# A change to a kernel

A Trainium2 kernel in Tile. Each change is traced through the code before it is run; then its result is given, and at the end why.

## The inputs

From the reference program:

~~~python
D_MODEL = 1024
BATCH = 1
SEQ = 256
DEPTH = 2
HEAD_DIM = 64
ROPE_THETA = 10000.0
RMS_EPS = 1e-6
QBLK = 128
NEG_INF = -1e30
GRID_W = 64
NA_HEADS = 8
NA_ROWS = 8
NA_COLS = 16
NA_WIDTH = NA_HEADS * HEAD_DIM
MLA_HEADS = 8
MLA_Q_RANK = 256
MLA_KV_RANK = 128
MLA_NOPE = 64
MLA_ROPE = 32
MLA_V = 64
DIL_PAIRS = ((128, 1), (512, 4), (2048, 16))
DIL_GROUPS = len(DIL_PAIRS)
DIL_HEADS = D_MODEL // HEAD_DIM
D_FF = 4 * D_MODEL
N_EVEN = (DEPTH + 1) // 2
N_ODD = DEPTH // 2
EVEN_IN = 3 * NA_WIDTH + MLA_Q_RANK + MLA_KV_RANK + MLA_ROPE
EVEN_MIX = NA_WIDTH + MLA_HEADS * MLA_V
ODD_IN = DIL_GROUPS * 3 * DIL_HEADS * HEAD_DIM
ODD_MIX = DIL_HEADS * HEAD_DIM
kernel_name = "hybrid_na_mla_dilated_encoder"
_drawn_inputs = setup_inputs
def setup_inputs(seed: int = 0) -> dict:
    key = jax.random.key(seed)
    ks = jax.random.split(key, 16)
    f32 = jnp.float32
    def nrm(k, shape, scale):
        return jax.random.normal(k, shape, f32) * scale
    return {
        "x": nrm(ks[0], (BATCH, SEQ, D_MODEL), 1.0),
        "norm_mix": 1.0 + nrm(ks[1], (DEPTH, D_MODEL), 0.1),
        "norm_mlp": 1.0 + nrm(ks[2], (DEPTH, D_MODEL), 0.1),
        "norm_final": 1.0 + nrm(ks[3], (D_MODEL,), 0.1),
        "ev_w_in": nrm(ks[4], (N_EVEN, D_MODEL, EVEN_IN), D_MODEL ** -0.5),
        "ev_rpb": nrm(ks[5], (N_EVEN, NA_HEADS, 2 * NA_ROWS - 1, 2 * NA_COLS - 1), 0.5),
        "ev_q_norm": 1.0 + nrm(ks[6], (N_EVEN, MLA_Q_RANK), 0.1),
        "ev_w_uq": nrm(ks[7], (N_EVEN, MLA_Q_RANK, MLA_HEADS * (MLA_NOPE + MLA_ROPE)), MLA_Q_RANK ** -0.5),
        "ev_kv_norm": 1.0 + nrm(ks[8], (N_EVEN, MLA_KV_RANK), 0.1),
        "ev_w_ukv": nrm(ks[9], (N_EVEN, MLA_KV_RANK, MLA_HEADS * (MLA_NOPE + MLA_V)), MLA_KV_RANK ** -0.5),
        "ev_w_o": nrm(ks[10], (N_EVEN, EVEN_MIX, D_MODEL), EVEN_MIX ** -0.5),
        "od_w_in": nrm(ks[11], (N_ODD, D_MODEL, ODD_IN), D_MODEL ** -0.5),
        "od_w_o": nrm(ks[12], (N_ODD, ODD_MIX, D_MODEL), ODD_MIX ** -0.5),
        "mlp_w1": nrm(ks[13], (DEPTH, D_MODEL, D_FF), D_MODEL ** -0.5),
        "mlp_w2": nrm(ks[14], (DEPTH, D_FF, D_MODEL), D_FF ** -0.5),
    }
def setup_inputs(seed=0):
    import zlib
    import numpy as np
    out = dict(_drawn_inputs(seed))
    spreads = {}
    factors = {'ev_q_norm': 5.2, 'ev_kv_norm': 3.392}
    for name, (base, spread) in spreads.items():
        noise = np.random.default_rng([zlib.crc32(name.encode()), seed]).standard_normal(out[name].shape)
        drawn = base * np.exp(spread * noise) if base else spread * noise
        out[name] = __import__('jax').numpy.asarray(drawn.astype(out[name].dtype))
    for name, factor in factors.items():
        out[name] = (out[name] * factor).astype(out[name].dtype)
    return out
~~~

## The kernel

This version passes the check below.

~~~python
from contextlib import ExitStack
import numpy as np
import concourse.bass as bass
import concourse.tile as tile
from concourse import mybir
from concourse.masks import make_identity
from concourse._compat import with_exitstack
F32 = mybir.dt.float32
F32R = mybir.dt.float32r
AF = mybir.ActivationFunctionType
ALU = mybir.AluOpType
ENG = mybir.EngineType
PSUM = bass.MemoryType.PSUM
P = 128
D = 1024
KT = D // P
T = 256
NT = T // P
HD = 64
GRID_W = 64
NEG = -1e30
EPS = 1e-6
MLA_SCALE = (64 + 32) ** -0.5
WCH = 2048
WBUFS = 3
RAWBUFS = 4
LOAD_AHEAD = 4
SPLIT_AHEAD = 2
WPARTS = 4
NORM_PRIO = 300
@with_exitstack
def trunk(ctx, tc, a, out):
    nc = tc.nc
    const = ctx.enter_context(tc.tile_pool(name="const", bufs=1))
    act = ctx.enter_context(tc.tile_pool(name="act", bufs=1))
    work = ctx.enter_context(tc.tile_pool(name="work", bufs=2))
    wraw = ctx.enter_context(tc.tile_pool(name="wraw", bufs=RAWBUFS))
    wsp = ctx.enter_context(tc.tile_pool(name="wsp", bufs=WBUFS))
    ps = ctx.enter_context(tc.tile_pool(name="ps", bufs=4, space=PSUM))
    def scratch(shape, name):
        n = int(np.prod(shape))
        v = work.tile([P, 512], F32, tag="scratch", name=name, bufs=12)[:, :n]
        if len(shape) == 2:
            v = v.rearrange("p (a b) -> p a b", b=shape[1])
        return v
    def pair_tile(pool, n, name, bufs, tag):
        return pool.tile([P, n, 2, T], F32R, tag=tag, name=name, bufs=bufs)
    def x_pair():
        return pair_tile(act, KT, "xT", 1, "xpair")
    def quarter_pair(name):
        return pair_tile(act, KT // 2, name, 2, "quarter")
    def halves(z):
        return (z[:, 0, :], z[:, 1, :]) if len(z.shape) == 3 else (z[:, :, 0, :], z[:, :, 1, :])
    def bank(tag):
        return ps.tile([P, 512], F32, tag=tag, name=tag)
    x = act.tile([P, KT, T], F32, name="x")
    warm = const.tile([P, 512], mybir.dt.bfloat16, name="warm")
    nc.vector.memset(warm, 0.0)
    idle = bank("acc")
    def keep_warm(n):
        for _ in range(n):
            nc.tensor.matmul(idle, warm[:, 0:P], warm, start=True, stop=True)
    keep_warm(8)
    gains = const.tile([P, 4 * KT], F32, name="gains")
    nc.scalar.dma_start(gains, a["gains"])
    ident = const.tile([P, P], F32, name="ident")
    make_identity(nc, ident)
    mhalf = const.tile([P, 1], F32, name="mhalf")
    nc.gpsimd.memset(mhalf, -0.5)
    table = const.tile([P, 1], F32, name="table")
    nc.scalar.activation(table, mhalf, AF.Copy)
    mean = const.tile([P, P], F32, name="mean")
    nc.gpsimd.memset(mean, 1.0 / D)
    specs = []
    def plan(name, n):
        for j in range(a[name].shape[0]):
            specs.append((a[name][j], n))
    def plan_mlp(layer):
        for j in (0, 1):
            specs.append((a["w1"][layer, j], WCH))
        for j in range(2, 16):
            specs.append((a["w1"][layer, j], WCH))
            specs.append((a["w2"][layer, j - 2], WCH))
        for j in (14, 15):
            specs.append((a["w2"][layer, j], WCH))
    plan("w_c", 4 * 416)
    plan("w_v", 4 * 512)
    plan("w_qk", WCH)
    plan("w_ukv", 1024)
    plan("w_uq", 2 * 768)
    plan("w_oe", 2 * D)
    plan_mlp(0)
    for u in range(8):
        ov = [(a["w_ov"][u, j], 4 * 384) for j in range(2)]
        oqk = [(a["w_oqk"][u, j], WCH) for j in range(3)]
        specs.extend(oqk + ov if u else ov + oqk)
    plan("w_oo", 2 * D)
    plan_mlp(1)
    parts = {}
    state = {"loaded": 0, "split": 0, "used": 0}
    def load_weight(pieces=1, before=lambda i: None):
        j = state["loaded"]
        src, n = specs[j]
        raw = wraw.tile([P, WCH], F32, tag="raw", name="raw")
        for i in range(pieces):
            c = cut(j, i, pieces)
            before(i)
            nc.sync.dma_start(raw[:, c], src[:, c])
        parts[j] = [raw, None, None]
        state["loaded"] = j + 1
    def cut(j, i, n):
        w = specs[j][1] // n
        return slice(i * w, (i + 1) * w)
    def split_piece(eng=None):
        j, i = divmod(state["split"], WPARTS)
        if i == 0:
            parts[j][1:] = (wsp.tile([P, WCH], F32R, tag=n, name=n) for n in ("whi", "wlo"))
        raw, hi, lo = (z[:, cut(j, i, WPARTS)] for z in parts[j])
        state["split"] += 1
        return split(hi, lo, raw, eng)
    def prefetch(loads, splits):
        while state["loaded"] < min(loads, len(specs)):
            load_weight()
        while state["split"] < min(splits, len(specs)) * WPARTS:
            split_piece()
    def weight():
        j = state["used"]
        prefetch(j + 1, j + 1)
        prefetch(j + LOAD_AHEAD, j + SPLIT_AHEAD)
        state["used"] = j + 1
        return parts.pop(j)[1:]
    def split(hi, lo, src, eng=None):
        a = nc.scalar.copy(hi, src).ins
        return a, (eng or nc.vector).tensor_tensor(lo, src, hi.bitcast(F32), op=ALU.subtract).ins
    def mm3(o, sh, sl, mh, ml, first, last):
        nc.tensor.matmul(o, sh, mh, start=first, stop=False)
        nc.tensor.matmul(o, sh, ml, start=False, stop=False)
        nc.tensor.matmul(o, sl, mh, start=False, stop=last)
    def mm2(o, sh, sl, m, first, last):
        both = lambda: nc.tensor.matmul(o, sh, m.rearrange("p v n -> p (v n)"), start=first, stop=last)
        low = lambda: nc.tensor.matmul(o[:, 0:T], sl, m[:, 0, :], start=False, stop=False)
        for step in (low, both) if last else (both, low):
            step()
    def joined(dst, o):
        nc.scalar.copy(dst, o[:, T:2 * T])
        nc.vector.tensor_tensor(dst, dst, o[:, 0:T], op=ALU.add)
    def two_heads(o, qk, ts):
        for n, (a, b) in enumerate(((0, 0), (0, 1), (1, 0))):
            for j in range(2):
                pb = slice(64 * j, 64 * j + 64)
                nc.tensor.matmul(o[j], qk[pb, 0, a, ts], qk[pb, 1, b, :], start=n == 0, stop=n == 2)
    def weave(main, side, lead=0):
        done = 0
        for i, step in enumerate(main):
            step()
            while done < len(side) and done * (len(main) - lead) < (i + 1 - lead) * len(side):
                side[done]()
                done += 1
    def tok(t):
        return slice(t * P, (t + 1) * P)
    def rsqrt(ss, tag):
        r = work.tile([P, 1], F32, tag="rstd" + tag, name="rstd")
        nc.gpsimd.tensor_tensor(r, ss, mhalf, op=ALU.pow)
        return r
    def two(z):
        return z.rearrange("p (f n) -> p f n", f=2)
    def prepare(k, n, xT, ts=slice(0, T)):
        hi, lo, gk = xT[:, k, 0, ts], xT[:, k, 1, ts], gains[:, n * KT + k:n * KT + k + 1]
        return (lambda: nc.scalar.activation(hi, x[:, k, ts], AF.Copy, scale=gk).ins,
                lambda: nc.vector.scalar_tensor_tensor(lo, x[:, k, ts], gk, hi.bitcast(F32), ALU.mult, ALU.subtract).ins)
    def add_squares(b, s):
        q = scratch([2, T], "q") if b else two(s)
        nc.scalar.activation(q, x[:, 2 * b:2 * b + 2, :], AF.Square)
        if b:
            nc.vector.tensor_tensor(two(s), two(s), q, op=ALU.add)
        if b == 3:
            nc.vector.tensor_tensor(s[:, 0:T], s[:, 0:T], s[:, T:2 * T], op=ALU.add)
    def columns(s):
        pr = bank("w")
        for t in range(NT):
            nc.tensor.matmul(pr[:, t:t + 1], s[:, tok(t)], mean[:, 0:1], start=True, stop=True)
        ms = work.tile([P, NT], F32, tag="ms", name="ms")
        nc.vector.tensor_scalar(ms, pr[:, 0:NT], EPS, None, ALU.add)
        return ms
    def rstd(s):
        r = work.tile([P, NT], F32, tag="rstd", name="rstd")
        nc.gpsimd.tensor_tensor(r, columns(s), mhalf.broadcast_to([P, NT]), op=ALU.pow)
        return r
    def inverse_columns(s):
        inv = columns(s)
        nc.vector.reciprocal(inv, inv)
        return inv
    def diagonal(r, t):
        dg = work.tile([P, P], F32, tag="diag", name="diag")
        nc.vector.tensor_scalar(dg, ident, r[:, t:t + 1], float(D), ALU.mult, ALU.mult)
        return dg
    def as_row(dg):
        pr = bank("w")
        for t in range(NT):
            nc.tensor.matmul(pr[:, tok(t)], mean, dg[t], start=True, stop=True)
        return pr[:, 0:T]
    def column(r, t):
        return r[:, t:t + 1]
    def sum_tile():
        return work.tile([P, 2 * T], F32, tag="squares", name="squares", bufs=1)
    def run_all(steps):
        for s in steps:
            s()
    def squares_behind(done):
        s = sum_tile()
        with tc.issue_after(done[0]), tc.issue_after(done[1]):
            for b in range(4):
                add_squares(b, s)
        return s
    def hand_over(accs, last, n):
        xT = x_pair()
        for b in range(4):
            last[b]()
            v, acc = x[:, 2 * b:2 * b + 2, :], two(accs[b])
            with tc.high_priority(NORM_PRIO):
                nc.vector.tensor_tensor(v, acc, v, op=ALU.add)
                for f in zip(*(prepare(k, n, xT) for k in (2 * b, 2 * b + 1))):
                    done = [step() for step in f]
        return xT, squares_behind(done)
    def hand_over_tokens(accs, last, n, inv):
        xT = x_pair()
        for i in range(4):
            t, ks = i // 2, range(4 * (i % 2), 4 * (i % 2) + 4)
            last[i]()
            with tc.high_priority(NORM_PRIO):
                y, pt = scratch([512], "down"), bank("w")
                nc.scalar.activation(y, accs[i], AF.Copy, scale=column(inv, t))
                for b in range(4):
                    nc.tensor.transpose(pt[:, tok(b)], y[:, tok(b)], ident)
                v = x[:, ks[0]:ks[0] + 4, tok(t)]
                nc.vector.tensor_tensor(v, pt.rearrange("p (b n) -> p b n", b=4), v, op=ALU.add)
                for f in zip(*(prepare(k, n, xT, tok(t)) for k in ks)):
                    done = [step() for step in f]
        return xT, squares_behind(done)
    def open_accs():
        return [bank("acc") for _ in range(4)]
    def onto(accs, w, c, m, first, last, fbs):
        for fb in fbs:
            cs = slice(c + fb * P, c + fb * P + P)
            o = accs[fb // 2][:, (fb % 2) * T:(fb % 2) * T + T]
            mm3(o, w[0][:, cs], w[1][:, cs], *halves(m), first and fb % 2 == 0, last and fb % 2 == 1)
    def out_steps(accs, mixed, wo, k):
        def step(fbs):
            if k // 2 not in wo:
                wo[k // 2] = weight()
            onto(accs, wo[k // 2], (k % 2) * D, mixed[k // 4][:, k % 4], k == 0, k == KT - 1, fbs)
        return [lambda fbs=fbs: step(fbs) for fbs in (range(0, 4), range(4, 8))]
    def out_last(accs, mixed, wo):
        def step(b):
            for k in (6, 7):
                if 3 not in wo:
                    wo[3] = weight()
                onto(accs, wo[3], (k % 2) * D, mixed[k // 4][:, k % 4], False, k == KT - 1, (2 * b, 2 * b + 1))
        return [lambda b=b: step(b) for b in range(4)]
    def mlp(mp, xT, invert, tail, make_down, beside=lambda j: None):
        hs = {}
        def up(j):
            w = weight()
            pu = [bank("w") for _ in range(2)]
            ranges = [range(4), range(4, 6), range(6, 8)] if j == 0 else [range(8)]
            for ks in ranges:
                for f in range(2):
                    for k in ks:
                        c = slice(k * 256 + f * P, k * 256 + f * P + P)
                        mm2(pu[f], w[0][:, c], w[1][:, c], xT[:, k], k == 0, k == KT - 1)
            u, h = scratch([2, T], "up"), scratch([2, T], "hsq")
            for f in range(2):
                joined(u[:, f], pu[f])
            nc.vector.scalar_tensor_tensor(h, u, 0.0, u, ALU.max, ALU.mult)
            hs[j] = pair_tile(mp, 2, "h", 4, "h")
            split(*halves(hs[j]), h)
        for j in range(3):
            up(j)
        inv = invert()
        accs = open_accs()
        down = make_down(accs, hs)
        for j in range(tail[0]):
            w = weight()
            for f in range(2):
                down(j, w, f)
            if j + 3 < 16:
                up(j + 3)
            beside(j)
        return accs, hs, inv, {j: weight() for j in tail}
    def mm_tokens(acc, hs, j, w, f, t, c0, c1, first, last):
        c = slice(f * D + c0, f * D + c1)
        mm3(acc, hs[j][:, f, 0, tok(t)], hs[j][:, f, 1, tok(t)], w[0][:, c], w[1][:, c], first, last)
    def make_down(ends):
        def down(accs, hs):
            def step(j, w, f):
                for i in range(4):
                    mm_tokens(accs[i], hs, j, w, f, i // 2, (i % 2) * 512, (i % 2) * 512 + 512, (j, f) == (0, 0), (j, f) == (ends[i], 1))
            return step
        return down
    def mlp_between(mp, xT, s):
        accs, hs, inv, w = mlp(mp, xT, lambda: inverse_columns(s), range(14, 16), make_down([15] * 4))
        def last(i):
            for j in w:
                for f in range(2):
                    mm_tokens(accs[i], hs, j, w[j], f, i // 2, (i % 2) * 512, (i % 2) * 512 + 512, False, (j, f) == (15, 1))
        return accs, [lambda i=i: last(i) for i in range(4)], inv
    def finish(mp, xT, s):
        HALF = [slice(0, 512), slice(512, D)]
        g = mp.tile([P, D], F32, name="gain")
        nc.sync.dma_start(g, a["norm_final"].partition_broadcast(P))
        xt = mp.tile([P, NT, D], F32, name="xt")
        tail = range(13, 16)
        def tokens_first(j):
            if j % 2 == 0 and j < 8:
                t, h = j // 4, j // 2 % 2
                pt = bank("w")
                for k in range(4):
                    nc.tensor.transpose(pt[:, k * P:(k + 1) * P], x[:, 4 * h + k, tok(t)], ident)
                nc.scalar.copy(xt[:, t, HALF[h]], pt)
        accs, hs, inv, w = mlp(mp, xT, lambda: inverse_columns(s), tail, make_down([15] * 3 + [tail[0] - 1]), tokens_first)
        jf = [(j, f) for j in w for f in range(2)]
        for j, f in jf:
            for h in range(2):
                mm_tokens(accs[h], hs, j, w[j], f, 0, h * 512, h * 512 + 512, False, (j, f) == (15, 1))
        def residual(t, cs, acc):
            nc.vector.scalar_tensor_tensor(xt[:, t, cs], acc, column(inv, t), xt[:, t, cs], ALU.mult, ALU.add)
        def square_sum(v, o):
            nc.scalar.activation(scratch([v.shape[-1]], "junk"), v, AF.Square, scale=D ** -0.5, accum_out=o)
        ss = work.tile([P, 4], F32, tag="ssf", name="ss")
        for h, cs in enumerate(HALF):
            residual(0, cs, accs[h])
            square_sum(xt[:, 0, cs], ss[:, h:h + 1])
        nc.vector.tensor_scalar(ss[:, 2:3], ss[:, 0:1], ss[:, 1:2], EPS, ALU.add, ALU.add)
        r = rsqrt(ss[:, 2:3], "x")
        for h, cs in enumerate(HALF):
            y = scratch([512], "y")
            nc.vector.scalar_tensor_tensor(y, xt[:, 0, cs], r, g[:, cs], ALU.mult, ALU.mult)
            nc.sync.dma_start(out[0:P, cs], y)
        ss = work.tile([P, 4], F32, tag="ssf", name="ss")
        xg = [scratch([512], "xg") for _ in range(2)]
        residual(1, HALF[1], accs[3])
        for i, (c0, c1) in enumerate(((0, 512), (512, 768), (768, D))):
            acc = bank("w") if i else accs[2]
            for n, (j, f) in enumerate(jf):
                mm_tokens(acc[:, 0:c1 - c0], hs, j, w[j], f, 1, c0, c1, i > 0 and n == 0, n == len(jf) - 1)
            v = xt[:, 1, c0:c1]
            residual(1, slice(c0, c1), acc[:, 0:c1 - c0])
            if i < 2:
                square_sum(v, ss[:, i:i + 1])
            else:
                nc.vector.tensor_scalar(ss[:, 2:3], ss[:, 0:1], ss[:, 1:2], EPS, ALU.add, ALU.add)
                nc.vector.tensor_tensor_reduce(out=scratch([c1 - c0], "junk"), in0=v, in1=v, op0=ALU.mult, op1=ALU.add,
                                               scale=1.0 / D, scalar=ss[:, 2:3], accum_out=ss[:, 3:4])
            nc.vector.tensor_tensor(xg[c0 // 512][:, c0 % 512:c0 % 512 + c1 - c0], v, g[:, c0:c1], op=ALU.mult)
        r = rsqrt(ss[:, 3:4], "x")
        nc.vector.tensor_scalar(xg[0], xg[0], r, None, ALU.mult)
        nc.sync.dma_start(out[P:T, HALF[0]], xg[0])
        nc.scalar.activation(xg[1], xg[1], AF.Copy, scale=r)
        nc.scalar.dma_start(out[P:T, HALF[1]], xg[1])
    def even(ep):
        xT = x_pair()
        xh, xl = halves(xT)
        for j in range(2):
            load_weight(4, lambda i: nc.sync.dma_start(x[:, 4 * j + i, :], a["x"][:, 4 * j + i, :]))
        load_weight(2)
        load_weight()
        both = ep.tile([P, 2, T], F32, name="both")
        cosr = ep.tile([P, NT, 32], F32, name="cosr")
        sinr = ep.tile([P, NT, 32], F32, name="sinr")
        gc = ep.tile([P, 384], F32, name="gc")
        def small_loads():
            nc.sync.dma_start(cosr, a["cos_r"])
            nc.sync.dma_start(sinr, a["sin_r"])
            nc.sync.dma_start(gc[:, 0:256], a["q_norm"].partition_broadcast(P))
            nc.sync.dma_start(gc[:, 256:384], a["kv_norm"].partition_broadcast(P))
        def rope(dst, src, n, cos, sin, half):
            w = 2 * half
            t1, t2 = scratch([n, w], "r1"), scratch([n, w], "r2")
            nc.vector.tensor_tensor(t1, src, cos.unsqueeze(1).broadcast_to([P, n, w]), op=ALU.mult)
            for lo, hi in ((0, half), (half, w)):
                nc.vector.tensor_tensor(t2[:, :, lo:hi], src[:, :, half - lo:half - lo + half],
                                        sin[:, lo:hi].unsqueeze(1).broadcast_to([P, n, half]), op=ALU.mult)
            nc.vector.tensor_tensor(dst, t1, t2, op=ALU.add)
        cT_h, cT_l = halves(quarter_pair("c"))
        kpe = ep.tile([P, NT, 32], F32, name="kpe")
        vna = ep.tile([P, NT, 512], F32, name="vna")
        def c_product(pc, wc, k, t):
            wh, wl = wc
            ws = slice((k % 4) * 416, (k % 4) * 416 + 416)
            mm3(pc[:, 0:416], xh[:, k, tok(t)], xl[:, k, tok(t)], wh[:, ws], wl[:, ws], k == 0, k == KT - 1)
        def c_tail(t, pc):
            rt = column(r, t)
            cn = scratch([384], "cn")
            for c0, c1, tg in ((0, 256, "q"), (256, 384, "c")):
                n = c1 - c0
                ss = work.tile([P, 1], F32, tag="ss" + tg, name="ss")
                junk = scratch([n], "junk")
                nc.scalar.activation(junk, pc[:, c0:c1], AF.Square, scale=rt, accum_out=ss)
                nc.vector.tensor_scalar(ss, ss, 1.0 / n, EPS, ALU.mult, ALU.add)
                rc = rsqrt(ss, tg)
                nc.vector.tensor_tensor(rc, rc, rt, op=ALU.mult)
                nc.vector.scalar_tensor_tensor(cn[:, c0:c1], pc[:, c0:c1], rc, gc[:, c0:c1], ALU.mult, ALU.mult)
            kp = scratch([32], "kp")
            nc.vector.tensor_scalar(kp, pc[:, 384:416], rt, None, ALU.mult)
            rope(kpe[:, t, :].unsqueeze(1), kp.unsqueeze(1), 1, cosr[:, t, :], sinr[:, t, :], 16)
            def step():
                pt = bank("w")
                for k in range(3):
                    nc.tensor.transpose(pt[:, k * P:(k + 1) * P], cn[:, k * P:(k + 1) * P], ident)
                split(cT_h[:, 0:3, tok(t)], cT_l[:, 0:3, tok(t)], pt[:, 0:384].rearrange("p (k n) -> p k n", k=3))
            return step
        def v_steps(t):
            hold = []
            def step(ks):
                if not hold:
                    hold.append(bank("acc"))
                for k in ks:
                    if t == 0 and k % 4 == 0:
                        wv.append(weight())
                    wh, wl = wv[k // 4]
                    ws = slice((k % 4) * 512, (k % 4) * 512 + 512)
                    mm3(hold[0], xh[:, k, tok(t)], xl[:, k, tok(t)], wh[:, ws], wl[:, ws], k == 0, k == KT - 1)
                return hold[0]
            return step
        def v_out(t, pv):
            nc.scalar.activation(vna[:, t, :], pv, AF.Copy, scale=column(r, t))
        wc, wv = [], []
        pc = [bank("acc") for _ in range(NT)]
        s = sum_tile()
        with tc.manual_schedule(engines={ENG.PE, ENG.Activation, ENG.DVE}):
            for k in range(KT):
                upper, lower = prepare(k, 0, xT)
                upper()
                lower()
                split_piece()
                if k % 4 == 0:
                    wc.append(parts[k // 4][1:])
                for t in range(NT):
                    c_product(pc[t], wc[k // 4], k, t)
                if k % 2:
                    add_squares(k // 2, s)
            state["used"] = 2
            del parts[0], parts[1]
            ins = [split_piece() for _ in range(WPARTS)][-1]
        with tc.issue_after(ins[0]), tc.issue_after(ins[1]):
            with tc.manual_schedule(engines={ENG.PE, ENG.Activation, ENG.DVE}):
                v0, v1 = v_steps(0), v_steps(1)
                v0(range(4))
                small_loads()
                r = rstd(s)
                dg = [diagonal(r, t) for t in range(NT)]
                v1(range(4))
                pv = v0(range(4, KT))
                turn_c = [c_tail(0, pc[0])]
                v_out(0, pv)
                turn_c.append(c_tail(1, pc[1]))
                v_out(1, v1(range(4, KT)))
        qk = {}
        def qk_steps(c):
            hold = {}
            def step(f, half):
                if not hold:
                    hold["w"], hold["q"] = weight(), scratch([2, T], "q32")
                if half == 0:
                    hold["p"] = bank("acc" if c else "w")
                (wh, wl), q32, pq = hold["w"], hold["q"], hold["p"]
                for k in range(4 * half, 4 * half + 4):
                    ws = slice(k * 256 + f * P, k * 256 + f * P + P)
                    mm2(pq, wh[:, ws], wl[:, ws], xT[:, k], k == 0, k == KT - 1)
                if half == 1:
                    joined(q32[:, f], pq)
                if f == 1 and half == 1:
                    qk[c] = pair_tile(ep, 2, "qk", 2, "qk")
                    nc.vector.tensor_tensor(q32, q32, both, op=ALU.mult)
                    split(*halves(qk[c]), q32)
            return [lambda f=f, h=h: step(f, h) for f in range(2) for h in range(2)]
        vml = ep.tile([P, NT, 512], F32, name="vml")
        mT = {}
        def heads_transposed(n, t, h, src):
            pt = bank("w")
            for i in range(4):
                nc.tensor.transpose(pt[0:96, i * P:(i + 1) * P], src[:, i, :], ident)
            hs = slice(4 * h, 4 * h + 4)
            split(*(mT[n][0:96, hs, v, tok(t)] for v in range(2)), pt[0:96].rearrange("p (i n) -> p i n", i=4))
        def uq_steps():
            hold, src = {}, {}
            def gemm(t, h):
                if not hold:
                    hold["w"] = weight()
                    mT["q"] = pair_tile(ep, KT, "mq", 1, "mq")
                wh, wl = hold["w"]
                pq = bank("acc")
                for k in range(2):
                    ws = slice(k * 768 + h * 384, k * 768 + h * 384 + 384)
                    mm3(pq[:, 0:384], cT_h[:, k, tok(t)], cT_l[:, k, tok(t)], wh[:, ws], wl[:, ws], k == 0, k == 1)
                pq4 = pq[:, 0:384].rearrange("p (h d) -> p h d", d=96)
                s = src[t, h] = scratch([4, 96], "qtok")
                nc.scalar.copy(s[:, :, 0:64], pq4[:, :, 0:64])
                rope(s[:, :, 64:96], pq4[:, :, 64:96], 4, cosr[:, t, :], sinr[:, t, :], 16)
            def turn(t, h):
                heads_transposed("q", t, h, src.pop((t, h)))
            th = [(t, h) for t in range(NT) for h in range(2)]
            return [lambda v=v: gemm(*v) for v in th], [lambda v=v: turn(*v) for v in th]
        def ukv_steps():
            hold, src = {}, {}
            def gemm(t, h):
                if not hold:
                    hold["w"] = weight()
                    mT["k"] = pair_tile(ep, KT, "mk", 1, "mk")
                wh, wl = hold["w"]
                pk = bank("acc")
                ws = slice(h * 512, h * 512 + 512)
                mm3(pk, cT_h[:, 2, tok(t)], cT_l[:, 2, tok(t)], wh[:, ws], wl[:, ws], True, True)
                pk4 = pk.rearrange("p (h d) -> p h d", d=128)
                s = src[t, h] = scratch([4, 96], "ktok")
                nc.scalar.copy(s[:, :, 0:64], pk4[:, :, 0:64])
                nc.gpsimd.tensor_copy(s[:, :, 64:96], kpe[:, t, :].unsqueeze(1).broadcast_to([P, 4, 32]))
                nc.vector.tensor_copy(vml[:, t, h * 256:(h + 1) * 256].rearrange("p (h d) -> p h d", d=64), pk4[:, :, 64:128])
            def turn(t, h):
                heads_transposed("k", t, h, src.pop((t, h)))
            th = [(t, h) for t in range(NT) for h in range(2)]
            return [lambda v=v: gemm(*v) for v in th], [lambda v=v: turn(*v) for v in th]
        mixed = [quarter_pair("oa"), None]
        items = [(0, t, hp) for hp in range(4) for t in range(NT)] + [(1, t, hp) for hp in range(4) for t in range(NT)]
        biases, probs, turned = {}, {}, {}
        def load_bias(n):
            if n < 8:
                _, t, hp = items[n]
                biases[n] = ep.tile([P, 2, T], F32, tag="bias", name="bias", bufs=2)
                nc.sync.dma_start(biases[n], a["rpb"][t, hp])
        def scores(n):
            kind, t, hp = items[n]
            load_bias(n + 2)
            sb = [bank("w")[:, 0:T] for _ in range(2)] if kind == 0 else bank("w").rearrange("p (j n) -> p j n", j=2)
            s_of = lambda j: sb[j] if kind == 0 else sb[:, j]
            if kind == 0:
                two_heads(sb, qk[hp], tok(t))
            else:
                for j in range(2):
                    h = 2 * hp + j
                    q, k = (halves(mT[n][0:96, h]) for n in "qk")
                    mm3(sb[:, j], q[0][:, tok(t)], q[1][:, tok(t)], *k, True, True)
            pp, sn = scratch([2, T], "pp"), scratch([2, T], "sn")
            mn, z, rz = (work.tile([P, 2], F32, tag=v, name=v, bufs=3) for v in ("mn", "z", "rz"))
            for j in range(2):
                o = s_of(j)
                if kind == 0:
                    nc.vector.tensor_tensor_reduce(out=sn[:, j], in0=o, in1=biases[n][:, j, :], op0=ALU.add, op1=ALU.min,
                                                   scale=-1.0, scalar=3e38, accum_out=mn[:, j:j + 1])
                else:
                    nc.vector.tensor_scalar(sn[:, j], o, -MLA_SCALE, None, ALU.mult, ALU.min, accum_out=mn[:, j:j + 1])
            for j in range(2):
                nc.scalar.activation(pp[:, j], sn[:, j], AF.Exp, bias=mn[:, j:j + 1], scale=-1.0, accum_out=z[:, j:j + 1])
            nc.vector.reciprocal(rz, z)
            for j in range(2):
                nc.scalar.activation(pp[:, j], pp[:, j], AF.Copy, scale=rz[:, j:j + 1])
            probs[n] = pp
        def turn_probs(n):
            pp = probs.pop(n)
            pt = bank("w")
            for b in range(4):
                nc.tensor.transpose(pt[:, b * P:(b + 1) * P], pp[:, b // 2, (b % 2) * P:(b % 2 + 1) * P], ident)
            turned[n] = scratch([4, P], "pts")
            nc.any.tensor_copy(out=turned[n], in_=pt.rearrange("p (b n) -> p b n", b=4))
        def mix(m):
            kind, _, hp = items[2 * m]
            if mixed[kind] is None:
                mixed[kind] = quarter_pair("ob")
            v = (vna, vml)[kind]
            pvo = bank("acc" if m < 3 else "w")
            for t in range(NT):
                pts = turned.pop(2 * m + t)
                for kk in range(NT):
                    for j in range(2):
                        h = 2 * hp + j
                        nc.tensor.matmul(pvo[64 * j:64 * j + 64, tok(t)], v[:, kk, h * 64:(h + 1) * 64], pts[:, 2 * j + kk, :],
                                         start=kk == 0, stop=kk == NT - 1)
            split(*halves(mixed[kind][:, hp]), pvo[:, 0:T])
        def attention():
            out, last = [], len(items) + 1
            for n in range(last + 1):
                first = [lambda n=n: mix((n - 3) // 2)] if n % 2 and n > 1 else []
                if n < len(items):
                    first.append(lambda n=n: scores(n))
                if first:
                    out.append(lambda f=first: run_all(f))
                if 0 <= n - 1 < len(items):
                    out.append(lambda n=n: turn_probs(n - 1))
                if n == 0:
                    out += [lambda: None] * 2
            return out
        (ug, ut), (kg, kt) = uq_steps(), ukv_steps()
        first = qk_steps(0)
        run_all(first[:1])
        load_bias(0)
        load_bias(1)
        run_all(first[1:3])
        row = as_row(dg)
        nc.scalar.mul(both[:, 0, :], row, HD ** -0.5)
        nc.scalar.copy(both[:, 1, :], row)
        run_all(first[3:])
        turn_c[0]()
        accs, wo = [], {}
        main = [(1.31, f) for c in range(1, 4) for f in qk_steps(c)]
        main.insert(1, (0, turn_c[1]))
        i = lambda t, h: 2 * t + h
        for h in range(2):
            main += [(.65, kg[i(0, h)]), (.98, ug[i(0, h)]), (.43, kt[i(0, h)]), (.65, kg[i(1, h)]), (.43, ut[i(0, h)]),
                     (.98, ug[i(1, h)]), (.43, kt[i(1, h)]), (.43, ut[i(1, h)])]
        main += [(0, lambda: accs.extend(open_accs()))]
        main += [(1.3, f) for k in range(6) for f in out_steps(accs, mixed, wo, k)]
        side = attention()
        at = -5
        total = sum(c for c, _ in main) + at
        done = 0
        for c, f in main:
            f()
            at += c
            while done < len(side) and done * total < at * len(side):
                side[done]()
                done += 1
        return accs, out_last(accs, mixed, wo)
    def odd(op, xT, s):
        xh, xl = halves(xT)
        cosT = op.tile([P, T], F32, name="cosT")
        sinT = op.tile([P, T], F32, name="sinT")
        mask = op.tile([P, NT, 384], F32, name="mask")
        for dst, nm in ((cosT, "cos_f"), (sinT, "sin_f"), (mask, "dil_mask")):
            nc.sync.dma_start(dst, a[nm])
        mixed = [quarter_pair("oa"), quarter_pair("ob")]
        k12 = []
        for i in range(2):
            z = op.tile([P, 2, 4, P], F32, name=f"k12_{i}")
            nc.gpsimd.memset(z, 0.0)
            k12.append(z)
        def unit_tiles(u):
            d = {"k12": k12[u % 2]}
            for n, shape, dt in (("q0", [P, 2, 2, T], F32R), ("q12", [P, 2, T], F32),
                                 ("v0", [P, NT, P], F32), ("v12", [P, 4, P], F32)):
                d[n] = op.tile(shape, dt, tag=n, name=n, bufs=2)
            return d
        def value_steps(d):
            wt, acc = [], {}
            def gemm(i, half):
                if len(wt) <= half:
                    wt.append(weight())
                if half == 0:
                    acc[i] = bank("acc")
                pq = acc[i]
                wh, wl = wt[half]
                for k in range(4):
                    ws = slice(k * 384, k * 384 + 384)
                    kk = 4 * half + k
                    mm3(pq[:, 0:384], xh[:, kk, tok(i)], xl[:, kk, tok(i)], wh[:, ws], wl[:, ws], kk == 0, kk == KT - 1)
            def out(i):
                pq, ri = acc[i], column(r[0], i)
                nc.vector.tensor_scalar(d["v0"][:, i, :], pq[:, 0:P], ri, None, ALU.mult)
                for c in range(2):
                    rows = slice(64 * c, 64 * c + 64)
                    nc.scalar.activation(d["v12"][0:64, 2 * i + c, :], pq[rows, P:2 * P], AF.Copy, scale=ri[rows])
                    nc.scalar.activation(d["v12"][64:P, 2 * i + c, :], pq[rows, 2 * P:3 * P], AF.Copy, scale=ri[rows])
            return [lambda i=i, h=h: gemm(i, h) for i in range(NT) for h in range(2)], [lambda i=i: out(i) for i in range(NT)]
        def qk_steps(d):
            hold = {}
            def gemm(b, f, half):
                if f == 0 and half == 0:
                    hold["w"], hold["s"] = weight(), scratch([2, T], "qk")
                if half == 0:
                    hold["p"] = bank("acc")
                (wh, wl), s, pq = hold["w"], hold["s"], hold["p"]
                for k in range(4 * half, 4 * half + 4):
                    ws = slice((f * KT + k) * P, (f * KT + k + 1) * P)
                    mm2(pq, wh[:, ws], wl[:, ws], xT[:, k], k == 0, k == KT - 1)
                if half == 1:
                    joined(s[:, f], pq)
                if f == 1 and half == 1:
                    rope(b, s)
            def rope(b, s):
                sw, r1 = scratch([2, T], "sw"), scratch([2, T], "r1")
                for r in range(0, P, 64):
                    nc.sync.dma_start(sw[r:r + 32], s[r + 32:r + 64])
                    nc.sync.dma_start(sw[r + 32:r + 64], s[r:r + 32])
                nc.vector.tensor_tensor(r1, s, cosT.unsqueeze(1).broadcast_to([P, 2, T]), op=ALU.mult)
                nc.vector.tensor_tensor(sw, sw, sinT.unsqueeze(1).broadcast_to([P, 2, T]), op=ALU.mult)
                if b == 0:
                    nc.vector.tensor_tensor(r1, r1, sw, op=ALU.add)
                    split(*halves(d["q0"]), r1)
                elif b == 1:
                    nc.vector.tensor_tensor(d["q12"], r1, sw, op=ALU.add)
                else:
                    for r in (0, 64):
                        cut = lambda z: z[r:r + 64].rearrange("p j (c n) -> p j c n", n=64)
                        nc.vector.tensor_tensor(d["k12"][r:r + 64, :, :, r:r + 64], cut(r1), cut(sw), op=ALU.add)
            return [lambda v=(b, f, h): gemm(*v) for b in range(3) for f in range(2) for h in range(2)]
        def all_values(d):
            g, o = value_steps(d)
            return [g[0], lambda: run_all([g[1], o[0]]), g[2], lambda: run_all([g[3], o[1]])]
        turned = {}
        def attention(u, d, other, pause=2):
            probs = {}
            def scores():
                ss = {(i, j): bank("w") for i in range(NT) for j in range(2)}
                for i in range(NT):
                    two_heads([ss[i, j][:, 0:T] for j in range(2)], d["q0"], tok(i))
                for i in range(NT):
                    for j in range(2):
                        for c in range(2):
                            rows = slice(64 * c, 64 * c + 64)
                            nc.tensor.matmul(ss[i, j][rows, T:T + P], d["q12"][:, j, i * P + 64 * c:i * P + 64 * c + 64],
                                             d["k12"][:, j, 2 * i + c, :], start=True, stop=True)
                other()
                for i in range(NT):
                    for j in range(2):
                        sn, pp = scratch([384], "sn"), scratch([384], "pp")
                        mn, z, rz = (work.tile([P, 1], F32, tag=v, name=v, bufs=4) for v in ("dmn", "dz", "drz"))
                        nc.vector.tensor_tensor_reduce(out=sn, in0=ss[i, j][:, 0:384], in1=mask[:, i, :], op0=ALU.add, op1=ALU.min,
                                                       scale=-(HD ** -0.5), scalar=3e38, accum_out=mn)
                        nc.scalar.activation(pp, sn, AF.Exp, bias=mn, scale=-1.0, accum_out=z)
                        nc.vector.reciprocal(rz, z)
                        nc.scalar.activation(pp, pp, AF.Copy, scale=rz)
                        probs[i, j] = pp
            def turn(i, j):
                pp = probs.pop((i, j))
                pt = bank("w")
                for b in range(3):
                    nc.tensor.transpose(pt[:, b * P:(b + 1) * P], pp[:, b * P:(b + 1) * P], ident)
                pts = turned[u, i, j] = op.tile([P, 3, P], F32, tag="pts", name="pts", bufs=6)
                nc.any.tensor_copy(out=pts, in_=pt[:, 0:384].rearrange("p (b n) -> p b n", b=3))
            wait = lambda: None
            return [scores] + [wait] * pause + [f for i in range(NT) for j in range(2) for f in (lambda i=i, j=j: turn(i, j), wait)]
        def mix(u, d, out_tag):
            pvo = bank(out_tag)
            for i in range(NT):
                pts = [turned.pop((u, i, j)) for j in range(2)]
                at = i * P
                for kk in range(NT):
                    for j in range(2):
                        cs = slice(64 * j, 64 * j + 64)
                        nc.tensor.matmul(pvo[cs, tok(i)], d["v0"][:, kk, cs], pts[j][:, kk, :], start=kk == 0, stop=False)
                for c in range(2):
                    qs = slice(64 * c, 64 * c + 64)
                    for j in range(2):
                        cs = slice(64 * j, 64 * j + 64)
                        nc.tensor.matmul(pvo[cs, at + 64 * c:at + 64 * c + 64], d["v12"][:, 2 * i + c, cs], pts[j][:, 2, qs],
                                         start=False, stop=c == 1)
            split(*halves(mixed[u // 4][:, u % 4]), pvo[:, 0:T])
        d, nd = unit_tiles(0), unit_tiles(1)
        v0, v_out = value_steps(d)
        run_all(v0)
        r = [rstd(s)]
        dg = [diagonal(r[0], t) for t in range(NT)]
        run_all(v_out)
        first = qk_steps(d)
        run_all(first[:2])
        row = as_row(dg)
        for z in (cosT, sinT):
            nc.vector.tensor_tensor(z, z, row, op=ALU.mult)
        run_all(first[2:])
        weave(qk_steps(nd) + all_values(nd), attention(0, d, lambda: None, 3), 3)
        for u in range(2, 8):
            pd, d, nd = d, nd, unit_tiles(u)
            side = attention(u - 1, d, lambda: mix(u - 2, pd, "acc"))
            weave(qk_steps(nd) + all_values(nd), side + [lambda: mix(6, d, "acc")] if u == 7 else side)
        accs, wo = open_accs(), {}
        side = attention(7, nd, lambda: None) + [lambda: mix(7, nd, "w")]
        weave([f for k in range(6) for f in out_steps(accs, mixed, wo, k)], side)
        return accs, out_last(accs, mixed, wo)
    def phase(name, fn, *args):
        with tc.tile_pool(name=name, bufs=1, reuse_waits="tile") as pool:
            return fn(pool, *args)
    accs, last = phase("even", even)
    xT, s = hand_over(accs, last, 1)
    accs, last, scale = phase("mlp0", mlp_between, xT, s)
    xT, s = hand_over_tokens(accs, last, 2, scale)
    accs, last = phase("odd", odd, xT, s)
    xT, s = hand_over(accs, last, 3)
    phase("mlp1", finish, xT, s)
def _tables(dim, order):
    inv = (np.float32(1.0) / (np.float32(10000.0) ** (np.arange(0, dim, 2, dtype=np.float32) / np.float32(dim)))).astype(np.float32)
    ang = (order.astype(np.float32)[:, None] * inv[None, :]).astype(np.float64)
    c, s = np.cos(ang).astype(np.float32), np.sin(ang).astype(np.float32)
    c, s = np.concatenate([c, c], 1), np.concatenate([-s, s], 1)
    lay = lambda z: np.ascontiguousarray(z.reshape(NT, P, dim).transpose(1, 0, 2))
    return lay(c), lay(s)
def _order():
    nat = np.arange(T)
    order = np.empty(T, np.int64)
    order[64 * (nat % 4) + 16 * ((nat // 4) % 4) + nat // 16] = nat
    return order
ORDER = _order()
def _constants():
    con = {}
    con["cos_r"], con["sin_r"] = _tables(32, ORDER)
    con["cos_f"], con["sin_f"] = (np.ascontiguousarray(np.tile(z.transpose(1, 0, 2).reshape(T, HD).T, (2, 1)))
                                  for z in _tables(HD, ORDER))
    q = ORDER.reshape(NT, P)
    own = ORDER.reshape(4, 64).repeat(64, axis=0).reshape(NT, P, 64)
    ok0 = np.abs(q[:, :, None] - ORDER[None, None, :]) <= 64
    d = q[:, :, None] - own
    ok1 = (d % 4 == 0) & (np.abs(d) <= 256)
    ok2 = (d % 16 == 0) & (np.abs(d) <= 1024)
    m = np.where(np.concatenate([ok0, ok1, ok2], 2), 0.0, NEG).astype(np.float32)
    con["dil_mask"] = np.ascontiguousarray(m.transpose(1, 0, 2))
    return con
def _layout(i):
    f = np.ascontiguousarray
    w = i["ev_w_in"][0]
    d = {"x": f(i["x"][0][ORDER].T.reshape(KT, P, T).transpose(1, 0, 2))}
    d["w_c"] = f(w[:, 1536:].reshape(2, 4, P, 416).transpose(0, 2, 1, 3).reshape(2, P, -1))
    d["w_qk"] = f(w[:, :1024].reshape(KT, P, 2, 4, P).transpose(3, 1, 0, 2, 4).reshape(4, P, -1))
    d["w_v"] = f(w[:, 1024:1536].reshape(2, 4, P, 512).transpose(0, 2, 1, 3).reshape(2, P, -1))
    d["w_uq"] = f(i["ev_w_uq"][0].reshape(1, 2, P, 768).transpose(0, 2, 1, 3).reshape(1, P, -1))
    d["w_ukv"] = f(i["ev_w_ukv"][0].reshape(1, P, 1024))
    d["w_oe"] = f(i["ev_w_o"][0].reshape(4, 2, P, D).transpose(0, 2, 1, 3).reshape(4, P, -1))
    d["w_oo"] = f(i["od_w_o"][0].reshape(4, 2, P, D).transpose(0, 2, 1, 3).reshape(4, P, -1))
    wo = i["od_w_in"][0].reshape(D, 3, 3, 8, 2, HD)
    cols = [(0, 0, 0), (0, 0, 1), (0, 1, 0), (0, 1, 1), (1, 0, 0), (2, 0, 0),
            (1, 0, 1), (2, 0, 1), (1, 1, 0), (2, 1, 0), (1, 1, 1), (2, 1, 1)]
    qk = np.stack([wo[:, g, s, :, j] for g, s, j in cols], 2).reshape(KT, P, 8, 3, 2, P)
    d["w_oqk"] = f(qk.transpose(2, 3, 1, 4, 0, 5).reshape(8, 3, P, WCH))
    d["w_ov"] = f(wo[:, :, 2].reshape(2, 4, P, 3, 8, P).transpose(4, 0, 2, 1, 3, 5).reshape(8, 2, P, 4 * 384))
    d["w1"] = f(i["mlp_w1"].reshape(2, KT, P, 16, 256).transpose(0, 3, 2, 1, 4).reshape(2, 16, P, WCH))
    d["w2"] = f(i["mlp_w2"].reshape(2, 16, 2, P, D).transpose(0, 1, 3, 2, 4).reshape(2, 16, P, WCH))
    r, c = np.arange(T) // GRID_W, np.arange(T) % GRID_W
    start = np.clip(c - 8, 0, GRID_W - 16)
    inside = (c[None, :] >= start[:, None]) & (c[None, :] < start[:, None] + 16)
    at_q, at_k = np.nonzero(inside)
    rp = np.full((8, T, T), NEG, np.float32)
    rp[:, at_q, at_k] = i["ev_rpb"][0][:, r[at_k] - r[at_q] + 7, c[at_k] - c[at_q] + 15]
    rp = rp[:, ORDER][:, :, ORDER]
    d["rpb"] = f(rp.reshape(4, 2, NT, P, T).transpose(2, 0, 3, 1, 4))
    d["q_norm"], d["kv_norm"] = f(i["ev_q_norm"][0]), f(i["ev_kv_norm"][0])
    d["norm_final"] = f(i["norm_final"])
    gains = np.stack([i["norm_mix"], i["norm_mlp"]], 1).reshape(4 * KT, P)
    d["gains"] = f(gains.T)
    return d
def kernel(**inputs):
    import concourse.bacc as bacc
    from concourse.bass_utils import run_bass_kernel_spmd as run
    arrays = _layout({k: np.asarray(v) for k, v in inputs.items()})
    arrays.update(_constants())
    nc = bacc.Bacc("TRN2", target_bir_lowering=False, num_devices=1)
    aps, given = {}, {}
    for name, v in arrays.items():
        given["in_" + name] = v
        aps[name] = nc.dram_tensor("in_" + name, v.shape, mybir.dt.from_np(v.dtype), kind="ExternalInput").ap()
    out = nc.dram_tensor("out", (T, D), F32, kind="ExternalOutput").ap()
    with tile.TileContext(nc) as tc:
        trunk(tc, aps, out)
    r = run(nc, [given], core_ids=[0])
    y = np.empty((1, T, D), np.float32)
    y[0, ORDER] = r.results[0]["out"]
    return y
~~~

## The check

Each version is built for the chip and then run in the instruction-level simulator with its race detector on. The run must end, and the outputs must be finite and agree with the reference within bounds. A version can fail by a data race, a semaphore race, a deadlock, NaN or inf, wrong values, a read of memory that it has not written, or a refusal by the build. The simulator fills memory that was never written with NaN and refuses most reads of bytes that still belong to an earlier tile. Tile gives a tile its slot at its first write; tiles of one tag take their slots in the order in which the code first writes them, while other ready work may be reordered; a deadlock over slots is found when the kernel is built. The race detector takes semaphore waits and drains, with what follows from them, as order. Queue order serves between TensorE's matmuls and transposes, except in the row-tile case below; on another engine it does not order a compute instruction's write after an earlier compute instruction's read, whatever the distance. It also counts as data races, when nothing orders them, two engines on one PSUM bank and 32-partition quadrant, reads included; two matmuls from different row tiles of one tiling mode into one bank and quadrant; and two Pool instructions in which different Q7 cores both read or both write the same 16 partitions, the cores being counted from each operand's start partition. A wait on an engine's compute instruction covers its earlier compute instructions. Most reads of SBUF or PSUM bytes last written under another tensor's name are refused, padding included.

## Change 1, to the kernel above

~~~diff
--- before.py
+++ after.py
@@ -628,14 +628,9 @@
         for dst, nm in ((cosT, "cos_f"), (sinT, "sin_f"), (mask, "dil_mask")):
             nc.sync.dma_start(dst, a[nm])
         mixed = [quarter_pair("oa"), quarter_pair("ob")]
-        k12 = []
-        for i in range(2):
-            z = op.tile([P, 2, 4, P], F32, name=f"k12_{i}")
-            nc.gpsimd.memset(z, 0.0)
-            k12.append(z)
         def unit_tiles(u):
-            d = {"k12": k12[u % 2]}
-            for n, shape, dt in (("q0", [P, 2, 2, T], F32R), ("q12", [P, 2, T], F32),
+            d = {}
+            for n, shape, dt in (("q0", [P, 2, 2, T], F32R), ("q12", [P, 2, T], F32), ("k12", [P, 2, T], F32),
                                  ("v0", [P, NT, P], F32), ("v12", [P, 4, P], F32)):
                 d[n] = op.tile(shape, dt, tag=n, name=n, bufs=2)
             return d
@@ -685,12 +680,8 @@
                 if b == 0:
                     nc.vector.tensor_tensor(r1, r1, sw, op=ALU.add)
                     split(*halves(d["q0"]), r1)
-                elif b == 1:
-                    nc.vector.tensor_tensor(d["q12"], r1, sw, op=ALU.add)
                 else:
-                    for r in (0, 64):
-                        cut = lambda z: z[r:r + 64].rearrange("p j (c n) -> p j c n", n=64)
-                        nc.vector.tensor_tensor(d["k12"][r:r + 64, :, :, r:r + 64], cut(r1), cut(sw), op=ALU.add)
+                    nc.vector.tensor_tensor(d[("q12", "k12")[b - 1]], r1, sw, op=ALU.add)
             return [lambda v=(b, f, h): gemm(*v) for b in range(3) for f in range(2) for h in range(2)]
         def all_values(d):
             g, o = value_steps(d)
@@ -703,11 +694,13 @@
                 for i in range(NT):
                     two_heads([ss[i, j][:, 0:T] for j in range(2)], d["q0"], tok(i))
                 for i in range(NT):
-                    for j in range(2):
+                    for turn in range(2):
                         for c in range(2):
-                            rows = slice(64 * c, 64 * c + 64)
-                            nc.tensor.matmul(ss[i, j][rows, T:T + P], d["q12"][:, j, i * P + 64 * c:i * P + 64 * c + 64],
-                                             d["k12"][:, j, 2 * i + c, :], start=True, stop=True)
+                            for g in range(2):
+                                j = (g + turn) % 2
+                                pb, own = slice(64 * g, 64 * g + 64), slice(i * P + 64 * c, i * P + 64 * c + 64)
+                                nc.tensor.matmul(ss[i, j][64 * c:64 * c + 64, T + 64 * g:T + 64 * g + 64], d["q12"][pb, j, own],
+                                                 d["k12"][pb, j, own], start=True, stop=True)
                 other()
                 for i in range(NT):
                     for j in range(2):
~~~

### Trace

1. The hunks, in order.
- Hunk 1: the two zero-filled tiles `k12_0`, `k12_1` of shape `[P, 2, 4, P]` and their GpSimd memsets go. `k12` becomes a per-unit tile `[P, 2, T]` F32, tag `k12`, `bufs=2`, in pool `op`.
- Hunk 2: for `b == 2`, one VectorE add writes all of `d["k12"]` in place of two block-diagonal writes. `b == 1` still writes `d["q12"]`.
- Hunk 3: the group 1 and 2 score matmuls change from K=128, N=128 to K=64, M=64, N=64. The loops are `turn`, `c`, `g`, with `j = (g + turn) % 2`. They touch the four `"w"` banks `ss[i, j]`, columns 256..383.

2. Hunk 1, space and slots. Old: 2 × 2·4·128·4 B = 8 KiB per partition. New: 2 × 2·256·4 B = 4 KiB. SBUF use falls. Is there a slot cycle? `k12` of unit u is first written in `rope(2, s)`, inside `qk_steps(nd)`. Its slot was held by unit u−2, whose last reader is `scores` of `attention(u-2)`, traced in the previous `weave`. In the weave for u=2, the side list reads unit 1 and the main list writes unit 2 into unit 0's slot. For u=7, unit 7 takes unit 5's slot, read in the weave for u=6. Each release precedes the write that needs it, so two slots suffice.

3. Hunk 1, removed waits. The memsets ordered only the writes and reads of the old tiles. Nothing else depended on them.

4. Hunk 2, who writes `k12` before the first read. `d[("q12", "k12")[b - 1]]` gives `q12` at b=1 and `k12` at b=2. `r1`, `sw` and the destination are all `[P, 2, T]`, start at partition 0, in SBUF, so the operands are legal and the whole tile is written under its own name. Unit 0 is written in `run_all(first[2:])` before `attention(0, ...)`. Unit u≥1 is written in the weave before the one that holds `attention(u)`. No unwritten byte is read.

5. Hunk 3, values. From `cols`, b=1, f=j holds `(1,0,j)` on partitions 0..63 and `(2,0,j)` on 64..127. b=2 holds the keys in the same layout. Old code: `k12[r:r+64, j, c', r:r+64]` was the key chunk c' of group r/64 + 1, zeros elsewhere. Output column T+64g+n was then the sum over rows 64g..64g+63 of q × k at token 64(2i+c)+n. New code: `pb = slice(64g, 64g+64)`, and `own` starts at iP+64c = 64(2i+c). The output goes to partitions 64c.., columns T+64g... This is the same product. Over `turn` and `g`, every (j, g) pair occurs once: turn 0 gives (0,0), (1,1); turn 1 gives (1,0), (0,1). Columns 256..383 of all four banks are fully written, so `ss[i, j][:, 0:384]` is covered.

6. Hunk 3, written-bits. Each matmul has `start=True, stop=True`. The Trainium skill, "PSUM — Partial Sum Buffer", states that a first matmul clears the bits, not the data, over the bank and the quadrants it writes. The `two_heads` groups on columns 0..255 have ended (`stop=n == 2`) before these matmuls, and nothing accumulates in these banks afterwards. The data survive.

7. Hunk 3, operand legality. `lhsT` is `q12[pb, j, own]`, 64×64, and `rhs` is `k12[pb, j, own]`. Both start at partition 64g and are fp32. The output starts at partition 64c. The Trainium skill, "TensorE: Matmul & The Clock Gate", takes the row tile from the operands' start partition and the column tile from the output's, at 0/32/64/96. Positions (64g, 64c) satisfy this.

8. Hunk 3, row tiles against banks. Trips for i=0, written as (bank, partitions, columns, row tile):
- m1: turn 0, c0, g0: `ss[0,0]`, 0..63, 256..319, row 0
- m2: turn 0, c0, g1: `ss[0,1]`, 0..63, 320..383, row 64
- m3: turn 0, c1, g0: `ss[0,0]`, 64..127, 256..319, row 0
- m4: turn 0, c1, g1: `ss[0,1]`, 64..127, 320..383, row 64
- m5: turn 1, c0, g0: `ss[0,1]`, 0..63, 256..319, row 0
- m6: turn 1, c0, g1: `ss[0,0]`, 0..63, 320..383, row 64
- m7: turn 1, c1, g0: `ss[0,1]`, 64..127, 256..319, row 0
- m8: turn 1, c1, g1: `ss[0,0]`, 64..127, 320..383, row 64

The trips for i=1 repeat this pattern on `ss[1,0]` and `ss[1,1]`.

9. Do two row tiles meet in one bank and quadrant? Direct neighbours never do: within a turn they alternate banks, and m4 and m5 share `ss[0,1]` but on different quadrants. Further apart they do meet. m2 (row 64) and m5 (row 0) both write `ss[0,1]`, quadrants 0 and 1. m1 and m6, m4 and m7, m3 and m8 pair up likewise. All eight are 64×64 matmuls, so they share one tiling mode. The columns differ, but the Trainium skill, "PSUM — Partial Sum Buffer", says different row tiles cannot access one bank at once, that software must synchronise them, and that the unit is bank × quadrant rather than address.

10. What orders m2 before m5? The printed loop has no drain, no semaphore and no instruction of another engine between them. Their bytes are disjoint, so no data dependency links them. Tile gives two TensorE instructions on one bank queue order only, and the check excludes queue order across row tiles. A wait on inputs cannot help. m5 waits at most for VectorE's writes of `q12` and `k12`, which came before m1 and so follow from none of these matmuls. m3 and m4 lie between the pair, but they carry no wait, and they run on other array tiles. The `turn` loop spaces the pair three instructions apart without ordering it. This is an unordered PSUM bank conflict.

11. Why this differs from the code before. The old matmuls contracted over all 128 rows, so there was a single row tile. `two_heads` gives each row tile its own bank, `o[j]` with `pb` from the same j, which keeps each bank on one row tile. The new loop cannot keep that pairing, because each bank needs both g=0 and g=1. The pair of `two_heads` into `ss[0,1]` from row 64 and m5 from row 0 is of 64×128 against 64×64 tiles, a different mode, and the finding does not rest on it.

12. Remaining places. The loop name `turn` is local to `scores` and does not rebind `attention`'s `turn`, and `j` is reassigned by the later loop. The VectorE readers of `ss` wait on TensorE through Tile. `other()` uses an `"acc"` bank.

13. Weighing. Space, slots, written bytes, operand positions and values all close, so the build should succeed. The first fault is in the first `scores`, unit 0, i=0: m5 writes `ss[0,1]`, quadrants 0–1, from row tile 0, unordered against m2 from row tile 64. It follows from the loop itself and holds on every schedule. The forecast is a data race reported as a PSUM bank conflict between row tiles.

Verdict before the run: it fails with a data race (chance of passing: 14 in 100).

### Result

The version failed with a data race.

~~~text
PsumBankConflict: PSUM bank conflict (core 0): PE WRITE(w_3538) and the earlier PE WRITE(w_3538) both use PSUM bank 5, partitions 0-31, and nothing orders them: the earlier instruction is PE instruction #1849 and engine PE is only synchronized with PE instructions through #1828. PSUM collision: two Tensor Engine matmuls from different row tiles (stationary operands at SBUF partitions 64 and 0, tiling mode 64x64) write the same PSUM bank quadrant (partitions 0-63 and 0-63) without ordering. The PE array runs different row tiles of one tiling mode concurrently; on trn2 this is NRT error 1004 (PSUM_COLLISION) at 4 or more fp32 columns per matmul and silently wrong sums at 1-2 columns.
Prior Instruction I-3554 :  PE Matmult out=[dt.float32@w_3538_set+320:[[512, 64], [1, 64]]] in=[dt.float32@k12_3185_set+33024:[[512, 64], [1, 64]], dt.float32@q12_3184_set+33024:[[512, 64], [1, 64]]] start_tensor_calc=True stop_tensor_calc=True tile_size=(64, 64) tile_position=(64, 0) 
Current Instruction I-3557 :  PE Matmult out=[dt.float32@w_3538_set+256:[[512, 64], [1, 64]]] in=[dt.float32@k12_3185_set+256:[[512, 64], [1, 64]], dt.float32@q12_3184_set+256:[[512, 64], [1, 64]]] start_tensor_calc=True stop_tensor_calc=True tile_size=(64, 64) tile_position=(0, 0) 
~~~

## Trying a fix

Steps 9 and 10 found it: I-3554 is m2 (`tile_position=(64, 0)`, column 320) and I-3557 is m5 (`(0, 0)`, column 256), both in `ss[0,1]`. A repair can give each bank one row tile; moving head j to partitions 64j does so for all pairs.

~~~diff
--- before.py
+++ after.py
@@ -695,11 +695,10 @@
                     two_heads([ss[i, j][:, 0:T] for j in range(2)], d["q0"], tok(i))
                 for i in range(NT):
-                    for turn in range(2):
+                    for g in range(2):
                         for c in range(2):
-                            for g in range(2):
-                                j = (g + turn) % 2
-                                pb, own = slice(64 * g, 64 * g + 64), slice(i * P + 64 * c, i * P + 64 * c + 64)
-                                nc.tensor.matmul(ss[i, j][64 * c:64 * c + 64, T + 64 * g:T + 64 * g + 64], d["q12"][pb, j, own],
-                                                 d["k12"][pb, j, own], start=True, stop=True)
+                            for j in range(2):
+                                pb, own = slice(64 * j, 64 * j + 64), slice(i * P + 64 * c, i * P + 64 * c + 64)
+                                nc.tensor.matmul(ss[i, j][64 * c:64 * c + 64, T + 64 * g:T + 64 * g + 64], d["q12"][pb, g, own],
+                                                 d["k12"][pb, g, own], start=True, stop=True)
                 other()
                 for i in range(NT):
@@ -808,6 +807,6 @@
     d["w_oo"] = f(i["od_w_o"][0].reshape(4, 2, P, D).transpose(0, 2, 1, 3).reshape(4, P, -1))
     wo = i["od_w_in"][0].reshape(D, 3, 3, 8, 2, HD)
-    cols = [(0, 0, 0), (0, 0, 1), (0, 1, 0), (0, 1, 1), (1, 0, 0), (2, 0, 0),
-            (1, 0, 1), (2, 0, 1), (1, 1, 0), (2, 1, 0), (1, 1, 1), (2, 1, 1)]
+    cols = [(0, 0, 0), (0, 0, 1), (0, 1, 0), (0, 1, 1), (1, 0, 0), (1, 0, 1),
+            (2, 0, 0), (2, 0, 1), (1, 1, 0), (1, 1, 1), (2, 1, 0), (2, 1, 1)]
     qk = np.stack([wo[:, g, s, :, j] for g, s, j in cols], 2).reshape(KT, P, 8, 3, 2, P)
     d["w_oqk"] = f(qk.transpose(2, 3, 1, 4, 0, 5).reshape(8, 3, P, WCH))
~~~

Bank `ss[i, j]` now takes every 64-row matmul, those of `two_heads` included, from row tile 64j. `cols` puts head j on partitions 64j and group g + 1 on f=g for queries and keys alike; `rope` treats both halves and both f alike, so columns T+64g keep their meaning. Shapes and slots stay. The main risk is a wrong column permutation, or a conflict after m5 that the first one hid; the recount finds neither. Chance of passing: 93 in 100.

The patched version passed the check.

The run confirms that the build, the race detector and the values accept the patched version; it was not run on a chip. The patch cures the fault: with `pb` taken from `j`, bank `ss[i, j]` keeps row tile 64j, with no wait added. The dense `k12` of the change stays, and the price is a new column order in `cols`. One row tile per bank is not the only possible repair: a wait or drain that orders the two row tiles would also meet the rule.

## Why change 1 failed

The rule is in the message: matmuls from different row tiles of one tiling mode may not write one bank and quadrant without ordering. In the original kernel these matmuls contracted over all 128 partitions of the zero-padded `k12`, so there was one row tile. A chip would be harmed where the two matmuls overlap: at 64 columns the message gives error 1004 (not run on a chip).

The trace in hindsight. Steps 8 to 10 decided it, and they hold: step 8 listed the two matmuls of the message, and step 10 found no wait between them. The result confirms m5 as the first reported instruction, ahead of the m1–m6 pair. It also shows that the build succeeded, which settles space, slots and operand positions. The failing run did not compare the values of step 5; the run of the patched version compared its outputs, under the new `cols` layout. The obstacle that step 11 names, a bank that needs both g=0 and g=1, binds only while g picks the partition half. In the patched version g picks the middle index and j the half.

To carry over. When a change puts matmuls of one tiling mode on different row tiles, as here by cutting K=128 into K=64 at partitions 0 and 64, list bank, quadrant and row tile for every matmul of the loop. Compare all pairs that no wait or drain orders, not only neighbours. Disjoint columns or a few matmuls in between do not order two row tiles in one bank and quadrant.
